# A change to a kernel

A Trainium2 kernel in raw Bass. Each change is traced through the code before it is run; then its result is given, and at the end why.

## The inputs

From the reference program:

~~~python
D_MODEL = 1024
BATCH = 1
SEQ = 512
DEPTH = 2
CTX_LEN = 256
GRID_W = 64
N_EVEN = (DEPTH + 1) // 2
N_ODD = DEPTH // 2
EPS = 1e-6
D_FOURIER = D_MODEL // 2
N_FOURIER_GROUPS = 4
FOURIER_GROUP_DIM = D_FOURIER // N_FOURIER_GROUPS
D_HYENA = D_MODEL // 2
HYENA_EMB_DIM = 33
HYENA_BANDS = (HYENA_EMB_DIM - 1) // 2
HYENA_FILTER_WIDTH = 64
HYENA_TARGET = 1e-2
HYENA_FAST_DECAY_PCT = 0.3
HYENA_SLOW_DECAY_PCT = 1.5
HYENA_MIN_DECAY = math.log(HYENA_TARGET) / HYENA_FAST_DECAY_PCT
HYENA_MAX_DECAY = math.log(HYENA_TARGET) / HYENA_SLOW_DECAY_PCT
MLA_HEADS = 16
Q_LORA_RANK = 256
KV_LORA_RANK = 128
QK_NOPE_DIM = 64
QK_ROPE_DIM = 32
V_HEAD_DIM = 64
QK_HEAD_DIM = QK_NOPE_DIM + QK_ROPE_DIM
ROPE_THETA = 10000.0
Q_BLOCK = 128
D_FF = 2816
N_MEM = 256
DA_HEADS = 4
DA_HEAD_DIM = 64
DA_V_DIM = 2 * DA_HEAD_DIM
DA_WIDTH = DA_HEADS * DA_V_DIM
HG_HEADS = 4
HG_DK = 128
HG_DV = 128
HG_WIDTH = HG_HEADS * HG_DV
HG_CHUNK = 64
HG_MIN_FORGET = 1e-20
MX_HEADS = 4
CONV_W = 3
def setup_inputs(seed=0):
    out = dict(first_inputs(seed))
    for name, value in second_inputs(seed + 1).items():
        if name != "x":
            out[name + "_2"] = value
    return out
def setup_inputs(seed=0):
    import zlib
    import numpy as np
    out = dict(_drawn_inputs(seed))
    spreads = {}
    factors = {'ctx': 3.252,
     'norm1': 7.996,
     'norm2': 33.733,
     'b_mod': 3.244,
     'ffn_conv_b': 64.0,
     'hy_conv_b': 8.0,
     'hy_filt_b1': 8.0,
     'hy_filt_b2': 8.0,
     'hy_filt_b3': 8.0,
     'hy_freq': 8.0,
     'mla_q_a_norm': 63.108,
     'mla_kv_a_norm': 64.0,
     'mla_q_norm': 58.258,
     'mla_k_norm': 64.0,
     'da_lambda_2': 3.129,
     'da_norm_g_2': 33.149,
     'hg_lb_fwd_2': 8.0,
     'hg_lb_bwd_2': 8.0,
     'hg_norm_g_2': 29.293,
     'conv_b_2': 6.651,
     'mem_2': 4.727,
     'w_mem_kv_2': 4.661}
    for name, (base, spread) in spreads.items():
        noise = np.random.default_rng([zlib.crc32(name.encode()), seed]).standard_normal(out[name].shape)
        drawn = base * np.exp(spread * noise) if base else spread * noise
        out[name] = __import__('jax').numpy.asarray(drawn.astype(out[name].dtype))
    for name, factor in factors.items():
        out[name] = (out[name] * factor).astype(out[name].dtype)
    return out
~~~

## The kernel

This version passes the check below. Parts that the changes do not touch are left out, as marked.

~~~python
import math
from contextlib import ExitStack
from functools import partial
import numpy as np
import concourse.bass as bass
from concourse import mybir
ALU = mybir.AluOpType
ACT = mybir.ActivationFunctionType
AX = mybir.AxisListType.X
F32 = mybir.dt.float32
F32R = mybir.dt.float32r
I32 = mybir.dt.int32
U8 = mybir.dt.uint8
D = 1024
S = 512
SC = 256
# ... lines 17 to 24 left out
NT = 8
# ... lines 26 to 43 left out
    def up(self, *key):
        self.n += 1
        if key:
            assert Steps.counted or key not in self.value, key
            self.value[key] = self.n
        return self.sem, 1
    def at(self, *key):
        if not Steps.counted:
            return self.sem, self.value.get(key, 0)
        return self.sem, self.value[key]
    def now(self):
        return self.sem, self.n
# ... lines 56 to 81 left out
        up = steps.up(*name)
# ... lines 83 to 85 left out
        before = self.former[key]
# ... lines 87 to 97 left out
    def wait_ge(self, sem, value):
        if value > self.met.get(id(sem), 0):
            self.met[id(sem)] = value
            self.e.wait_ge(sem, value)
# ... lines 102 to 116 left out
        self.copy, self.activation, self.mul = e.copy, e.activation, e.mul
# ... lines 118 to 143 left out
        at = self.beside.setdefault(self.n, [])
        if name not in at:
            at.append(name)
    def ap(self, r):
        src, parts, n = self.order[r]
        return self.tile[0:parts, r % SLOTS, 0:n]
# ... lines 150 to 152 left out
        up = steps.up(*name)
# ... lines 154 to 161 left out
class Linear:
    def __init__(self, ring, name):
        self.ring, self.name, self.groups = ring, name, []
# ... lines 165 to 171 left out
    def rows(self, src, n0, n1, kt, per=8, k0=0, kind="n"):
        for n in range(n0, n1):
# ... lines 174 to 177 left out
def last_of(gen):
    for _ in gen:
        pass
def program(nc, dr, out):
    ctx = ExitStack()
    with ctx:
        def sb(name, shape, dt=F32):
            return ctx.enter_context(nc.sbuf_tensor(name, shape, dt))
        def sem(name):
            return ctx.enter_context(nc.semaphore(name))
        X = sb("X", [128, 8, S])
        CX = sb("CX", [128, 8, SC])
        ringt = sb("ring", [128, SLOTS, SLOT])
# ... lines 191 to 197 stand in the diff
        masks = sb("masks", [128, 5 * 128], U8)
        T = sb("T", [128, NT, 512])
        WH = sb("WH", [128, SPLITS, SLOT], F32R)
        WL = sb("WL", [128, SPLITS, SLOT], F32R)
        base = (nc.sbuf_base + 31) // 32 * 32
        slab = sb("slab", [128, ARENA + 8])
# ... lines 204 to 206 left out
        HC = nc.alloc_sbuf_tensor_at("HC", [128, 8, 2, SC], F32R, offset=base + 4 * 20480)
        PS = [ctx.enter_context(nc.psum_tensor(f"ps{i}", [128, 512], F32)) for i in range(8)]
        bank = Banks()
        ring = Ring(ringt, [sem(f"ring{i}_landed") for i in range(SLOTS)])
        works = {}
        for w_ in ("split", "mod", "norm", "lin", "filt", "four", "hyena", "ffn", "mla", "att", "turn", "da", "mem",
                   "hgrn", "start"):
            works[w_] = Work(sem, w_)
        split, mod, nm, lin, filt, four = (works[x] for x in ("split", "mod", "norm", "lin", "filt", "four"))
        hy, fw, mla, att, trn, da, mem, hg, st0 = (works[x] for x in ("hyena", "ffn", "mla", "att", "turn", "da", "mem",
                                                                     "hgrn", "start"))
        lds = {}
        for x in ("pv", "ident", "x", "cx", "rows", "masks", "pos", "invf", "z", "fw", "rope", "mem0", "mem1"):
            lds[x] = (sem(f"{x}_landed"), 16)
        def ps(*key):
            return PS[bank.place[key]]
        def col(name, i, parts=128):
            return pv[0:parts, PCOLS[name] + i:PCOLS[name] + i + 1]
        def buf(off, *dims):
            n = 1
            for d in dims:
                n *= d
            assert off + n <= ARENA, (off, n)
            a = AR[:, off:off + n]
            if len(dims) == 2:
                a = a.rearrange("p (a b) -> p a b", a=dims[0])
            elif len(dims) == 3:
                a = a.rearrange("p (a b c) -> p a b c", a=dims[0], b=dims[1])
            return a
# ... lines 236 to 276 left out
        def cast_to(act, upto):
            while ring.cast <= min(upto, len(ring.splits) - 1):
# ... lines 279 to 285 left out
                act.copy(WH[:, p % SPLITS, 0:n], ring.ap(r)).then_inc(*split.a.up("high", p))
# ... lines 287 to 295 left out
        def linear_pe(pe, L, ins, beside=None, groups=None):
            for g in L.groups if groups is None else groups:
                streams = ins(g)
                bs = [bank.take(L.name, g.key, i) for i in range(len(streams))]
                for p, k0, k1 in g.units:
                    assert ring.next() == p
                    pe.wait_ge(*split.g.at("low", p))
                    for k in range(k0, k1):
# ... lines 304 to 314 left out
                        for i, (get, N, ready) in enumerate(streams):
                            m = pe.matmul(PS[bs[i]][:, 0:N], low, get(k)[0], False, k == g.kt - 1)
# ... lines 317 to 319 left out
        def token_pe(pe, L, g, ready, beside=None):
            bs = [bank.take(L.name, g.key, t) for t in range(4)]
            for p, k0, k1 in g.units:
                assert ring.next() == p
                pe.wait_ge(*split.g.at("low", p))
                for k in range(k0, k1):
# ... lines 326 to 330 left out
                    for t in range(4):
# ... lines 332 to 334 left out
                        pe.matmul(PS[bs[t]][:, :], xh[:, tt], high, k == 0, False)
                        pe.matmul(PS[bs[t]][:, :], xh[:, tt], low, False, False)
                        m = pe.matmul(PS[bs[t]][:, :], xl[:, tt], high, False, k == 7)
                m.then_inc(*split.pe.up("used", p))
                if beside is not None:
                    next(beside, None)
        def adaln_pe(pe, chunks):
            def turned(c):
                pe.wait_ge(*mod.a.at("row", c))
# ... lines 344 to 354 stand in the diff
                for q in range(4):
                    r = ring.raw(dr["w_mod"][c // 12][c % 12][q], 1024)
# ... lines 357 to 363 stand in the diff
                before = c
                yield
            turned(before)
        def adaln_a(act, chunks):
            for c in chunks:
# ... lines 369 to 375 stand in the diff
            def added(c):
                i, f = c // 12, c % 12
                at = PCOLS["b_mod"] + 48 * i + 4 * f
                dve.wait_ge(*mod.pe.at("turned", c))
                dve.tensor_tensor(mods[i][:, 4 * f:4 * f + 4, :],
                                  ps("mod_t", c)[:, 0:8].rearrange("p (a b) -> p a b", a=4),
                                  pv[:, at:at + 4].unsqueeze(2).to_broadcast([128, 4, 2]),
                                  ALU.add).then_inc(*bank.emptied(("mod_t", c), mod.v, "added", c))
            before = None
            for c in chunks:
                if before is not None:
                    added(before)
                before = c
                yield
            added(before)
        def scales_v(dve, i, name, part):
            dve.wait_ge(*mod.v.now())
            for s in range(2):
                d = sm[:, 80 + 8 * s:88 + 8 * s]
                dve.scalar_tensor_tensor(d, mods[i][:, part * 8:part * 8 + 8, s], 1.0,
                                         pv[:, PCOLS[name] + 8 * i:PCOLS[name] + 8 * i + 8],
                                         ALU.add, ALU.mult).then_inc(*nm.v.up())
        def squares_a(act, name, src, N, KT, waits=()):
            for k in range(KT):
# ... lines 400 to 403 left out
                act.activation(T[:, 2 + k % 4, 0:N], src(k), ACT.Square).then_inc(*nm.a.up("square", name, k))
        def squares_pe(pe, name, N, KT):
            b = bank.take("sum", name)
            pe.wait_ge(*bank.free("sum", name))
            for k in range(KT):
                pe.wait_ge(*nm.a.at("square", name, k))
                pe.matmul(PS[b][:, 0:N], ones[:, :], T[:, 2 + k % 4, 0:N], k == 0,
                          k == KT - 1).then_inc(*nm.pe.up("sum", name, k))
            nm.pe.mark("total", name)
        def total_pe(pe, name, acc, N, bname="sum"):
            b = bank.take(bname, name)
            pe.wait_ge(*bank.free(bname, name))
            pe.wait_ge(*nm.g.at("add", name, 7))
            pe.matmul(PS[b][:, 0:N], ones[:, :], T[:, acc, 0:N], True, True).then_inc(*nm.pe.up("total" if bname == "sum" else "mean", name))
        def gather_g(pool, name, k, acc, src, N, done):
            pool.wait_ge(*done)
            if k == 0:
                pool.tensor_copy(T[:, acc, 0:N], src).then_inc(*nm.g.up("add", name, k))
            else:
                pool.wait_ge(*nm.g.at("add", name, k - 1))
                pool.tensor_tensor(T[:, acc, 0:N], T[:, acc, 0:N], src, ALU.add).then_inc(*nm.g.up("add", name, k))
        def root_v(dve, name, N, DD, r, eps):
            dve.wait_ge(*nm.pe.at("total", name))
            dve.tensor_scalar(T[:, r, 0:N], ps("sum", name)[:, 0:N], 1.0 / DD, eps, ALU.mult,
                              ALU.add).then_inc(*bank.emptied(("sum", name), nm.v, "ms", name))
        def root_a(act, name, N, r):
            act.wait_ge(*nm.v.at("ms", name))
            act.activation(T[:, r, 0:N], T[:, r, 0:N], ACT.Sqrt).then_inc(*nm.a.up("root", name))
        def inverse_v(dve, name, N, r):
            dve.wait_ge(*nm.a.at("root", name))
            dve.reciprocal(T[:, r, 0:N], T[:, r, 0:N]).then_inc(*nm.v.up("inverse", name))
# ... lines 435 to 437 left out
        def mod_streams(name, i, part, gains):
            res = []
            for s in range(2):
                res.append(Stream(name + "xc"[s], lambda k, s=s: xs[s][:, k, :], (S, SC)[s],
                                  lambda k, s=s: sm[:, 80 + 8 * s + k:81 + 8 * s + k],
                                  lambda k, s=s: mods[i][:, part * 8 + k, s:s + 1], halves[s], r=s))
            return res
        def part_items(sts):
            return [(k, s) for k in range(8) for s in range(len(sts))]
        def in_pool(k, inplace):
            return k % 2 == 1 and not inplace
        def part_d(sts, j, k, s, inplace):
            return sts[s].src(k) if inplace else T[:, 2 + j % 4, 0:sts[s].N]
        def parts_v(dve, name, sts, inplace=False):
            items = part_items(sts)
            nst = len(sts)
            def low(j):
                k, s = items[j]
                if in_pool(k, inplace):
                    return
                hi, lo = sts[s].parts(k)
                dve.wait_ge(*nm.a.at("high", name, j))
                dve.scalar_tensor_tensor(lo, part_d(sts, j, k, s, inplace), sts[s].bias(k), hi, ALU.add,
                                         ALU.subtract).then_inc(*nm.v.up("low", name, j))
            for q in sts:
                dve.wait_ge(*nm.v.at("inverse", q.name))
            for j, (k, s) in enumerate(items):
                if j >= 4 and not inplace:
                    dve.wait_ge(*(nm.g if in_pool(items[j - 4][0], inplace) else nm.v).at("low", name, j - 4))
                q = sts[s]
                dve.scalar_tensor_tensor(part_d(sts, j, k, s, inplace), q.src(k), q.gain(k), T[:, q.r, 0:q.N], ALU.mult,
                                         ALU.mult).then_inc(*nm.v.up("scaled", name, j))
                if j >= nst:
                    low(j - nst)
            for j in range(len(items) - nst, len(items)):
                low(j)
        def parts_a(act, name, sts, inplace=False):
            items = part_items(sts)
            for j, (k, s) in enumerate(items):
                q, d = sts[s], part_d(sts, j, k, s, inplace)
                act.wait_ge(*nm.v.at("scaled", name, j))
                if in_pool(k, inplace):
                    act.activation(d, d, ACT.Identity, bias=q.bias(k)).then_inc(*nm.a.up())
                    act.wait_ge(*nm.a.now())
                    act.copy(q.parts(k)[0], d).then_inc(*nm.a.up("high", name, j))
                else:
                    act.activation(q.parts(k)[0], d, ACT.Identity, bias=q.bias(k)).then_inc(*nm.a.up("high", name, j))
            if inplace:
                for j, (k, s) in enumerate(items):
                    q, d = sts[s], part_d(sts, j, k, s, inplace)
                    act.wait_ge(*nm.v.at("low", name, j))
                    act.activation(d, d, ACT.Identity, bias=q.bias(k)).then_inc(*nm.a.up("kept", name, k))
        def parts_g(pool, name, sts):
            for j, (k, s) in enumerate(part_items(sts)):
                if in_pool(k, False):
                    hi, lo = sts[s].parts(k)
                    pool.wait_ge(*nm.a.at("high", name, j))
                    pool.tensor_tensor(lo, part_d(sts, j, k, s, False), hi,
# ... lines 496 to 506 stand in the diff
                root_a(act, q.name, q.N, q.r)
            parts_a(act, name, sts)
        def centre_pe(pe, q):
            squares_pe(pe, q.name, S, 8)
        def centre_v(dve, q):
            for k in range(8):
                dve.wait_ge(*nm.a.at("mean", q.name))
                dve.tensor_tensor(X[:, k, :], X[:, k, :], T[:, 1, :], ALU.subtract).then_inc(*nm.v.up("off", q.name, k))
            root_v(dve, q.name, S, D, 0, LN_EPS)
            inverse_v(dve, q.name, S, 0)
        def centre_a(act, q):
            act.wait_ge(*nm.pe.at("mean", q.name))
            act.mul(T[:, 1, :], ps("mean", q.name)[:, :], 1.0 / D).then_inc(
                *bank.emptied(("mean", q.name), nm.a, "mean", q.name))
            for k in range(8):
# ... lines 522 to 524 left out
                act.activation(T[:, 2 + k % 4, :], X[:, k, :], ACT.Square).then_inc(*nm.a.up("square", q.name, k))
            root_a(act, q.name, S, 0)
        def residual_v(dve, L, g, n, part, layer, nst):
            for s in range(nst):
                d = xs[s][:, n, :]
                dve.wait_ge(*split.pe.at("used", g.last))
                dve.scalar_tensor_tensor(d, ps(L.name, g.key, s)[:, 0:(S, SC)[s]],
                                         mods[layer][:, part * 8 + n, s:s + 1], d, ALU.mult, ALU.add).then_inc(
                    *bank.emptied((L.name, g.key, s), lin.v, "res", L.name, g.key, s))
        def residual_a(act, L, g, n, sums):
            for s, name in enumerate(sums):
                j = n * len(sums) + s
                act.wait_ge(*lin.v.at("res", L.name, g.key, s))
                if j >= 2:
                    act.wait_ge(*nm.g.at("add", sums[(j - 2) % len(sums)], (j - 2) // len(sums)))
# ... lines 540 to 561 left out
        def conv_v(dve, steps, a_steps, name, key, dst, src, N, w0, w2):
            dve.wait_ge(*a_steps.at("conv", *name))
            dve.scalar_tensor_tensor(dst[:, 1:N], src[:, 0:N - 1], w0, dst[:, 1:N], ALU.mult,
                                     ALU.add).then_inc(*steps.up())
            dve.wait_ge(*steps.now())
            dve.scalar_tensor_tensor(dst[:, 0:N - 1], src[:, 1:N], w2, dst[:, 0:N - 1], ALU.mult,
                                     ALU.add).then_inc(*bank.emptied(key, steps, "conv", *name))
        def sine_v(dve, name, dst, src, k, quarter):
            dve.wait_ge(*filt.v.now())
            dve.tensor_scalar(k, src, 1.0 / TWO_PI, 0.25 * quarter, ALU.mult, ALU.add).then_inc(*filt.v.up())
            dve.wait_ge(*filt.v.now())
            dve.tensor_scalar(k, k, MAGIC, None, ALU.add).then_inc(*filt.v.up())
# ... lines 574 to 576 left out
            dve.scalar_tensor_tensor(dst, k, -C1, src, ALU.mult, ALU.add).then_inc(*filt.v.up())
            dve.wait_ge(*filt.v.now())
            dve.scalar_tensor_tensor(dst, k, -C2, dst, ALU.mult, ALU.add).then_inc(*filt.v.up())
            dve.wait_ge(*filt.v.now())
            dve.scalar_tensor_tensor(dst, k, -C3, dst, ALU.mult, ALU.add).then_inc(*filt.v.up())
            if quarter:
                dve.wait_ge(*filt.v.now())
                dve.tensor_scalar(dst, dst, 0.5 * math.pi * quarter, None, ALU.add).then_inc(*filt.v.up())
            dve.wait_ge(*filt.v.now())
            dve.tensor_scalar(dst, dst, 3.1415925, -3.1415925, ALU.min, ALU.max).then_inc(*filt.v.up("angle", *name))
        def filter_pe(pe):
            pe.wait_ge(*lds["z"])
            pe.wait_ge(*lds["fw"])
# ... lines 590 to 601 left out
        def filter_v(dve):
            fq = col("filt", 0, 64)
            for li in range(3):
                for h, (c0, c1) in enumerate(HALF):
                    dve.wait_ge(*filt.pe.at("layer", li, h))
                    dve.tensor_scalar(za[0:64, c0:c1], ps("filt", li, h)[0:64, 0:c1 - c0], col("filt", 1 + li, 64), fq,
                                      ALU.add, ALU.mult).then_inc(*bank.emptied(("filt", li, h), filt.v))
# ... lines 609 to 612 left out
            dve.wait_ge(*lds["pos"])
            dve.wait_ge(*lds["invf"])
            dve.tensor_copy(sm[:, 76:80], sm[:, 64:68].bitcast(I32)).then_inc(*filt.v.up())
# ... lines 616 to 633 left out
        def in_pe(pe, beside):
            sts = mod_streams("n0", 0, 0, "norm1")
            linear_pe(pe, L_in, lambda g: [(halves[s], (S, SC)[s], parts_done("n0", sts, s)) for s in range(2)], beside)
            next(beside, None)
        def in_a(act, beside):
            for g in L_in.groups:
# ... lines 640 to 642 left out
                for s, N in enumerate((S, SC)):
                    act.wait_ge(*split.pe.at("used", g.last))
                    o = ps(L_in.name, n, s)[:, 0:N]
                    if n < 4:
                        act.copy(in_dst(n, s), o).then_inc(*bank.emptied((L_in.name, n, s), lin.a, "in", n, s))
# ... lines 648 to 700 left out
        def four_evict(eng, copy, steps, s, odd):
            L, LT = ((S, 4), (SC, 2))[s]
            ab = buf(O_HP, LT, 4, 256)
            for t in range(LT):
                eng.wait_ge(*four.pe.at("a", s, t, odd))
                copy(ab[:, t, 2 * odd:2 * odd + 2, :], ps("fa", s, t, odd)[:, :].rearrange("p (a b) -> p a b", a=2)).then_inc(
                    *bank.emptied(("fa", s, t, odd), steps, "a", s, t))
            for g in (odd, odd + 2):
                eng.wait_ge(*four.pe.at("b", s, LT - 1))
                copy(fbuf(O_U, g, s), ps("fb", s, g)[:, 0:L]).then_inc(*bank.emptied(("fb", s, g), steps, "b", s, g))
# ... lines 711 to 792 left out
        def hyena_v(dve, s, side):
# ... lines 794 to 800 left out
            for t in range(LT):
                r = hyena_decay.get((s, t), 0)
                dve.wait_ge(*ring.landed(r))
                for d in range(2):
# ... lines 805 to 809 left out
                    dve.tensor_tensor(T[:, h, :], ps("h", s, t, d)[:, :], ring.ap(r), ALU.mult).then_inc(*up)
                    if (d, t) == (1, 0):
                        dve.wait_ge(*hy.v.now())
                        dve.memset(T[0:1, h, :], 0.0).then_inc(*hy.v.up())
# ... lines 814 to 816 left out
                dve.tensor_tensor(hp[:, t, :], T[:, h, :], T[:, h + 1, :], ALU.add).then_inc(*hy.v.up())
                dve.tensor_tensor(hm[:, t, :], T[:, h, :], T[:, h + 1, :], ALU.subtract).then_inc(
# ... lines 819 to 822 left out
            for f in range(LT):
# ... lines 824 to 847 left out
                dve.tensor_tensor(Y[:, 2 * f + 1, :], HR, HI, ALU.add).then_inc(*hy.v.up())
# ... lines 849 to 854 left out
            for c in range(4):
                dve.wait_ge(*hy.pe.at("idft", s, LT - 1))
                dve.scalar_tensor_tensor(T[:, c, 0:L], fbuf(O_VV, c, s), col("hy_bias", c), ps("idft", s, c)[:, 0:L],
                                         ALU.mult, ALU.add).then_inc(*bank.emptied(("idft", s, c), hy.v))
                dve.wait_ge(*hy.v.now())
                dve.tensor_tensor(fbuf(O_X0, c, s), T[:, c, 0:L], fbuf(O_X0, c, s), ALU.mult).then_inc(
                    *hy.v.up("out", s, c))
        def hyena_a(act, s, side):
            L, LT = ((S, 4), (SC, 2))[s]
            for t in range(1, LT, 2):
                act.wait_ge(*hy.pe.at("ut", s, t))
                act.copy(ut[:, t, :], ps("ut", s, t)[:, :]).then_inc(*bank.emptied(("ut", s, t), hy.a))
# ... lines 867 to 869 left out
            for t in range(LT):
                for d in range(2):
# ... lines 872 to 874 left out
                    act.activation(T[:, 4 + d, :], T[:, 2 * (t % 2) + d, :], ACT.Abs).then_inc(
# ... lines 876 to 888 left out
        def out_a(act):
            act.wait_ge(*hy.pe.at("idft", 1, 1))
            for k in range(8):
                for s in range(2):
# ... lines 893 to 896 left out
                    act.copy(halves[s](k)[0], y_of(k, s)).then_inc(*trn.a.up("y", k, s))
# ... lines 898 to 932 left out
        def ffn_a(act, L, cw, cb, val_conv, down_a):
            slots = 8 if L.nst == 2 else 12
            for g in L.groups:
# ... lines 936 to 951 left out
                for s in range(L.nst):
# ... lines 953 to 956 left out
                    else:
# ... lines 958 to 961 left out
                        act.copy(hidden(L, n, s)[0], d).then_inc(*fw.a.up("high", L.name, n, s))
# ... lines 963 to 1024 left out
        KT = [buf(9408, 4, 768), buf(16192, 4, 768)]
# ... lines 1026 to 1037 left out
        def low_rank_pe(pe):
            sts = mod_streams("n2", 1, 0, "norm1")
# ... lines 1040 to 1060 left out
        def low_rank_a(act):
            for g in L_a.groups:
# ... lines 1063 to 1066 left out
                for s in range(1 + (g.key == 2)):
                    dst = aq[:, g.key, :] if g.key < 2 else ckv[:, 0:512] if s == 0 else ckv[:, 512:768]
                    act.copy(dst, ps(L_a.name, g.key, s)[:, 0:(S, SC)[s]]).then_inc(
# ... lines 1070 to 1381 left out
        def mla_out_a(act):
            for k in range(8):
                act.wait_ge(*trn.pe.at("o", k))
                act.copy(hx(k)[0], ps("o", k)[:, :]).then_inc(*trn.a.up("o", k))
# ... lines 1386 to 1401 left out
        def plus_v(dve, L, g, n, first, kept):
# ... lines 1403 to 1405 left out
            if first:
                dve.wait_ge(*nm.a.at("kept", kept, n))
                dve.scalar_tensor_tensor(X[:, n, :], X[:, n, :], ALPHA, o, ALU.mult, ALU.add).then_inc(*up)
            else:
                dve.tensor_tensor(X[:, n, :], X[:, n, :], o, ALU.add).then_inc(*up)
# ... lines 1411 to 1443 left out
        def tok_a(act, l):
            for g in L_tok[l].groups:
                cast_to(act, g.last + 2)
                for t in range(4):
                    act.wait_ge(*split.pe.at("used", g.last))
                    act.copy((qt, kt_, vt)[g.key][:, t, :], ps(L_tok[l].name, g.key, t)[:, :]).then_inc(
                        *bank.emptied((L_tok[l].name, g.key, t), da.a, "tok", l, g.key, t))
            cast_to(act, g.last + 3)
            for h in range(4):
                act.wait_ge(*da.pe.at("turn", l, h, 1))
                act.copy(kT2[:, h, :], ps("qk", l, h, 1)[:, :]).then_inc(
# ... lines 1455 to 1457 left out
        def tok_v(dve, l):
# ... lines 1459 to 1478 left out
            dve.tensor_reduce(sm[:, 76:78], lp, AX, ALU.add).then_inc(*da.v.up("lam sums", l))
# ... lines 1480 to 1482 left out
            dve.tensor_scalar(sm[:, 78:79], sm[:, 78:79], -lam_init, None, ALU.add).then_inc(*da.v.up("lam", l))
# ... lines 1484 to 1512 left out
        def da_v(dve, l, stage, i):
            s8 = st[:, (i % 4) * 8:(i % 4) * 8 + 8]
            if stage == 1:
                for d in range(2):
                    dve.wait_ge(*da.pe.at("scores", l, i, d))
                    dve.tensor_reduce(s8[:, d:d + 1], ps("ds", l, i, d)[:, :], AX, ALU.max).then_inc(*da.v.up())
                dve.wait_ge(*da.v.now())
                dve.tensor_scalar(s8[:, 2:4], s8[:, 0:2], -0.125, None, ALU.mult).then_inc(*da.v.up("max", l, i))
            elif stage == 2:
# ... lines 1522 to 1528 left out
                dve.scalar_tensor_tensor(P0[:, i % 3, :], P1[:, i % 3, :], s8[:, 7:8], P0[:, i % 3, :], ALU.mult,
                                         ALU.add).then_inc(*da.v.up("mixed", l, i))
        def da_a(act, l, stage, i):
# ... lines 1532 to 1542 left out
            elif stage == 3:
# ... lines 1544 to 1546 left out
                act.copy(PT2[:, i % 2, :], ps("dt", l, i)[:, :]).then_inc(
                    *bank.emptied(("dt", l, i), da.a, "flip", l, i))
            elif stage == 4:
                h = i // 4
                act.wait_ge(*da.pe.at("values", l, i))
                act.copy(MIXD[:, i % 4, h * 128:h * 128 + 128], ps("dv", l, i)[:, 0:128]).then_inc(
                    *bank.emptied(("dv", l, i), da.a, "out", l, i))
        def mem_pe(pe, l, ready):
            for n in range(4):
                b = bank.take("mk", l, n)
                pe.wait_ge(*bank.free("mk", l, n))
                pe.wait_ge(*lds[f"mem{l}"])
# ... lines 1559 to 1579 left out
        def mem_a(act, l):
            for n in range(4):
                act.wait_ge(*mem.pe.at("mk", l, n))
                act.copy(mk[:, n, :], ps("mk", l, n)[:, 0:SC]).then_inc(*bank.emptied(("mk", l, n), mem.a))
                yield
            for t in range(2):
                act.wait_ge(*mem.pe.at("mv", l, 3))
                act.copy(mv[:, t, :], ps("mv", l, t)[:, :]).then_inc(*bank.emptied(("mv", l, t), mem.a))
            yield
            for g in L_mq[l].groups:
                cast_to(act, g.last + 2)
                act.wait_ge(*split.pe.at("used", g.last))
                act.copy(mq[g.key - 12], ps(L_mq[l].name, g.key, 0)[:, :]).then_inc(
# ... lines 1593 to 1651 left out
        def bounds_v(dve, l):
            for d, name in enumerate(("hg_lb_fwd_2", "hg_lb_bwd_2")):
# ... lines 1654 to 1661 left out
                dve.tensor_tensor(m, e0, e1, ALU.add).then_inc(*hg.v.up())
# ... lines 1663 to 1671 left out
                else:
                    dve.tensor_tensor(lb, e0, e1, ALU.add).then_inc(*hg.v.up())
# ... lines 1674 to 1676 left out
                dve.tensor_scalar(sm[:, 168 + 4 * d:172 + 4 * d], lb, -1.0, 1.0, ALU.mult, ALU.add).then_inc(*hg.v.up())
# ... lines 1678 to 1681 left out
        def gates_v(dve, l):
            for n in range(8):
                d, h = n // 4, n % 4
                dve.wait_ge(*hg.a.at("sigmoid", l, n))
                dve.tensor_scalar(FG[:, n, :], FG[:, n, :], sm[:, 168 + n:169 + n], sm[:, 160 + n:161 + n], ALU.mult,
                                  ALU.add).then_inc(*hg.v.up())
# ... lines 1688 to 1690 left out
                dve.tensor_scalar(K2[:, n, :], FG[:, n, :], -1.0, 1.0, ALU.mult, ALU.add).then_inc(
# ... lines 1692 to 1694 left out
                if d:
                    dve.wait_ge(*hg.v.at("K", l, 0, n))
                    dve.tensor_tensor(KD[:, h, :], K2[:, h, :], K2[:, n, :], ALU.add).then_inc(*hg.v.up("KD", l, h))
# ... lines 1698 to 1715 left out
        def recur_in_a(act, l):
# ... lines 1717 to 1727 left out
            for g in L_hv[l].groups:
                for q in range(4):
                    cast_to(act, g.units[q][0] + 2)
                for t in range(4):
                    act.wait_ge(*split.pe.at("used", g.last))
                    up = bank.emptied((L_hv[l].name, g.key, t), hg.a, "tok", l, g.key, t)
                    if g.key == 3:
                        act.copy(vi[:, t, :], ps(L_hv[l].name, g.key, t)[:, :]).then_inc(*up)
# ... lines 1736 to 1759 left out
        def equal_a(act, l, h):
            act.wait_ge(*hg.pe.at("equal", l, h))
            act.copy(DG[:, h, :], ps("eq", l, h)[:, :]).then_inc(*bank.emptied(("eq", l, h), hg.a, "equal", l, h))
# ... lines 1763 to 1807 left out
        def level_a(act, l, lev, h):
# ... lines 1809 to 1816 left out
            if lev == 7:
                act.copy(AC[:, h, :], o).then_inc(*up)
# ... lines 1819 to 1854 left out
        def far_a(act, l, h):
            for side in range(2):
                act.wait_ge(*hg.pe.at("far", l, h, side))
                act.copy(AD[:, h, 512 * side:512 * side + 512], ps("far", l, h, side)[:, :]).then_inc(
# ... lines 1859 to 1922 left out
        def mix_a(act, l):
            act.wait_ge(*hg.v.at("mix", l, 3))
            act.wait_ge(*hg.pe.at("out", l, 3))
            for x in range(3):
                for k in range(4):
                    act.wait_ge(*trn.pe.at("mix", l, x, k))
                    act.copy(mixed(4 * x + k)[0], ps("mix", l, x, k)[:, :]).then_inc(*trn.a.up("mix", l, x, k))
# ... lines 1930 to 1940 left out
        def mix_g(pool, l, name):
            for g in L_mix[l].groups:
                rest_to(pool, g.last + 2)
                gather_g(pool, name, g.key, 6, X[:, g.key, :], S, lin.v.at("res", L_mix[l].name, g.key, 0))
# ... lines 1945 to 1952 left out
        def ffb_g(pool, L, name):
            def down(pool, L, g):
                if is_final(L, g):
                    gather_g(pool, name, g.key[1], 6, X[:, g.key[1], :], S, lin.v.at("res", L.name, g.key, 0))
            ffn_g(pool, L, down)
        ln_in = ln_stream("ln_in", "ln_in_g_2", "ln_in_b_2", 0)
        ln_1 = [ln_stream(f"ln1_{l}", "ln1_g_2", "ln1_b_2", 8 * l) for l in range(2)]
        ln_2 = [ln_stream(f"ln2_{l}", "ln2_g_2", "ln2_b_2", 8 * l) for l in range(2)]
# ... lines 1961 to 1975 stand in the diff
                hyena_pe(pe, s, side)
            last_of(side)
            out_pe(pe)
            sts = mod_streams("n1", 0, 3, "norm2")
            ffn_pe(pe, L_ffn0, lambda s: parts_done("n1", sts, s))
            total_pe(pe, "n2x", 6, S)
            total_pe(pe, "n2c", 7, SC)
# ... lines 1983 to 1986 left out
            sts = mod_streams("n3", 1, 3, "norm2")[0:1]
            ffn_pe(pe, L_ffn1, lambda s: parts_done("n3", sts, s))
            ring.here("mem0")
            ln_pe(pe, ln_in)
            for l in range(2):
# ... lines 1992 to 1999 left out
                if l == 0:
                    ring.here("mem1")
                mix_pe(pe, l)
                ln_pe(pe, ln_1[l])
                ready1 = parts_done(ln_1[l].name, [ln_1[l]], 0, True)
                ffn_pe(pe, L_ffb[l], lambda s: ready1)
# ... lines 2006 to 2021 stand in the diff
                hyena_v(dve, s, side)
            last_of(side)
            out_v(dve)
            scales_v(dve, 0, "norm2", 4)
            norm_v(dve, "n1", mod_streams("n1", 0, 3, "norm2"))
            ffn1_v(dve, L_ffn0)
            scales_v(dve, 1, "norm1", 1)
            norm_v(dve, "n2", mod_streams("n2", 1, 0, "norm1"))
# ... lines 2030 to 2033 left out
            norm_v(dve, "n3", mod_streams("n3", 1, 3, "norm2")[0:1])
# ... lines 2035 to 2046 left out
                ffb_v(dve, l, ln_1[l].name)
                if l == 0:
                    ln_v(dve, ln_2[l])
            centre_v(dve, ln_2[1])
            dve.wait_ge(*nm.v.now())
            for k in range(8):
                dve.scalar_tensor_tensor(X[:, k, :], X[:, k, :], col("ln2_g_2", 8 + k), T[:, 0, :], ALU.mult,
# ... lines 2054 to 2072 stand in the diff
                hyena_a(act, s, side)
            last_of(side)
            out_a(act)
            norm_a(act, "n1", mod_streams("n1", 0, 3, "norm2"))
            ffn1_a(act, L_ffn0, ["n2x", "n2c"])
            norm_a(act, "n2", mod_streams("n2", 1, 0, "norm1"))
# ... lines 2079 to 2081 left out
            norm_a(act, "n3", mod_streams("n3", 1, 3, "norm2")[0:1])
# ... lines 2083 to 2096 left out
                ffb_a(act, l)
                if l == 0:
                    ln_a(act, ln_2[l])
            centre_a(act, ln_2[1])
            for k in range(8):
                act.wait_ge(*nm.v.at("last", k))
# ... lines 2103 to 2108 stand in the diff
            in_g(pool)
            out_g(pool)
            parts_g(pool, "n1", mod_streams("n1", 0, 3, "norm2"))
            ffn1_g(pool, L_ffn0, ["n2x", "n2c"])
            parts_g(pool, "n2", mod_streams("n2", 1, 0, "norm1"))
            low_rank_g(pool)
            mla_out_g(pool)
            parts_g(pool, "n3", mod_streams("n3", 1, 3, "norm2")[0:1])
# ... lines 2117 to 2121 left out
                rest_to(pool, g.last + 3)
                recur_in_g(pool, l)
                none_ = Nothing()
                recurrence(none_, lambda lev, h: level_g(pool, l, lev, h), none_, none_, lambda h: iter(()))
                mix_g(pool, l, ln_1[l].name)
                ffb_g(pool, L_ffb[l], ln_2[l].name)
# ... lines 2128 to 2140 stand in the diff
                        sp.dma_start(wf[0:64, :], dr["filt_w"]).then_inc(*lds["fw"])
                    elif name == "rope":
                        sp.wait_ge(*nm.v.at("small"))
                        sp.dma_start(tabs, dr["rope1f"].rearrange("p (a b) -> p a b", a=4)).then_inc(*lds["rope"])
                    elif name == "mem0":
                        sp.wait_ge(*lin.v.at("res", "ffn1", (1, 7), 0))
                        sp.dma_start(CX[:, :, :], dr["memT"]).then_inc(*lds["mem0"])
                    else:
                        sp.wait_ge(*hg.pe.at("out", 0, 3))
                        sp.wait_ge(*hg.v.at("mix", 0, 3))
                        sp.dma_start(CX[:, :, :], dr["memT"]).then_inc(*lds["mem1"])
                if r < len(ring.order):
                    src, parts, n = ring.order[r]
                    if r >= SLOTS:
                        sp.wait_ge(*ring.freed[r - SLOTS])
                    sp.dma_start(ring.ap(r), src).then_inc(ring.landed(r)[0], 16)
            for k in range(8):
                sp.wait_ge(*nm.a.at("last", k))
            sp.dma_start(out, X[:, :, :]).then_inc(*s_out)
            sp.wait_ge(*s_out)
# ... lines 2161 to 2189 left out
def constants():
# ... lines 2191 to 2224 left out
        N = 2 * L
# ... lines 2226 to 2241 left out
    masks = m.transpose(1, 0, 2).reshape(128, 5 * 128)
# ... lines 2243 to 2245 left out
def kernel(**inputs):
# ... lines 2247 to 2257 left out
        K, N = w.shape[-2:]
# ... lines 2259 to 2262 left out
        K, N = w.shape[-2:]
# ... lines 2264 to 2309 left out
    arrays, dr = {}, {}
    for name, v in arr.items():
        v = _np.ascontiguousarray(v)
        arrays[f"in_{name}"] = v
        dr[name] = nc.dram_tensor(f"in_{name}", v.shape, _mybir.dt.from_np(v.dtype), kind="ExternalInput").ap()
# ... lines 2315 to 2319 left out
~~~

## The check

Each version is built for the chip and then run in the instruction-level simulator with its race detector on. The run must end, and the outputs must be finite and agree with the reference within bounds. A version can fail by a data race, a semaphore race, a deadlock, NaN or inf, wrong values, a read of memory that it has not written, or a refusal by the build. The simulator fills memory that was never written with NaN and refuses most reads of bytes that still belong to an earlier tile.

## Change 1, to the kernel above

~~~diff
--- before.py
+++ after.py
@@ -191,7 +191,8 @@
         pv = sb("pv", [128, NP])
         rows = sb("rows", [128, NROW])
         mods = [sb("mod0", [128, 48, 2]), sb("mod1", [128, 48, 2])]
-        cs = sb("cs", [128, 8, 2])
+        cs = sb("cs", [128, 8, 32])
+        pick = sb("pick", [128, 2])
         sm = sb("sm", [128, 256])
         ident = sb("ident", [128, 128])
         ones = sb("ones", [128, 128])
@@ -344,11 +345,12 @@
                 b = bank.take("mod_t", c)
                 pe.wait_ge(*bank.free("mod_t", c))
                 for j in range(4):
-                    m = pe.transpose(PS[b][:, 2 * j:2 * j + 2], T[0:2, 6 + c % 2, j * 128:j * 128 + 128],
-                                     ident[0:2, 0:2])
+                    m = pe.matmul(PS[b][:, 2 * j:2 * j + 2], T[:, 6 + c % 2, j * 128:j * 128 + 128], pick[:, :], True,
+                                  True)
                 m.then_inc(*mod.pe.up("turned", c))
             before = None
             pe.wait_ge(*mod.a.at("cond"))
+            pe.wait_ge(*mod.v.at("pick"))
             for c in chunks:
                 b = bank.take("mod", c)
                 pe.wait_ge(*bank.free("mod", c))
@@ -357,7 +359,8 @@
                     pe.wait_ge(*ring.landed(r))
                     for j in range(2):
                         k = 2 * q + j
-                        m = pe.matmul(PS[b][0:2, :], cs[:, k, :], ring.ap(r)[:, j * 512:j * 512 + 512], k == 0, k == 7)
+                        o = PS[b][32 * (k % 4):32 * (k % 4) + 32, :]
+                        m = pe.matmul(o, cs[:, k, :], ring.ap(r)[:, j * 512:j * 512 + 512], k < 4, k >= 4)
                     m.then_inc(*ring.frees(r, mod.pe, "row", c, q))
                 if before is not None:
                     turned(before)
@@ -369,7 +372,7 @@
                 act.wait_ge(*mod.pe.at("row", c, 3))
                 if c >= 2:
                     act.wait_ge(*mod.pe.at("turned", c - 2))
-                act.copy(T[0:2, 6 + c % 2, :], ps("mod", c)[0:2, :]).then_inc(
+                act.copy(T[:, 6 + c % 2, :], ps("mod", c)[:, :]).then_inc(
                     *bank.emptied(("mod", c), mod.a, "row", c))
                 yield
         def adaln_v(dve, chunks):
@@ -496,11 +499,13 @@
                                        ALU.subtract).then_inc(*nm.g.up("low", name, j))
         def parts_done(name, sts, s, inplace=False):
             return lambda k: [(nm.g if in_pool(k, inplace) else nm.v).at("low", name, k * len(sts) + s)]
-        def norm_v(dve, name, sts):
+        def roots_v(dve, sts):
             for q in sts:
                 root_v(dve, q.name, q.N, D, q.r, EPS)
             for q in sts:
                 inverse_v(dve, q.name, q.N, q.r)
+        def norm_v(dve, name, sts):
+            roots_v(dve, sts)
             parts_v(dve, name, sts)
         def norm_a(act, name, sts):
             for q in sts:
@@ -1961,15 +1966,14 @@
         ins_of = [ln_in, ln_2[0]]
         def tensor(pe):
             pe.wait_ge(*lds["ident"])
+            pe.wait_ge(*st0.g.at("ones"))
+            for x in (("n0x", S), ("n0c", SC)):
+                squares_pe(pe, *x, 8)
             last_of(adaln_pe(pe, range(0, 4)))
             ring.here("inputs")
             ring.ask(SPLITS)
-            pe.wait_ge(*st0.g.at("ones"))
-            for x in (("n0x", S), ("n0c", SC)):
-                squares_pe(pe, *x, 8)
-            last_of(adaln_pe(pe, range(4, 8)))
             in_pe(pe, filter_pe(pe))
-            side = adaln_pe(pe, range(8, 16))
+            side = adaln_pe(pe, range(4, 16))
             for s in range(2):
                 four_pe(pe, s)
             for s in range(2):
@@ -2006,16 +2010,20 @@
                 ln_pe(pe, ln_2[l])
         def vector(dve):
             dve.wait_ge(*lds["pv"])
-            last_of(adaln_v(dve, range(0, 4)))
+            dve.wait_ge(*lds["ident"])
+            dve.tensor_reduce(pick[:, :], ident[:, :].rearrange("p (g s) -> p s g", g=4)[:, 0:2, :], AX,
+                              ALU.add).then_inc(*mod.v.up("pick"))
             dve.wait_ge(*lds["masks"])
             dve.tensor_copy(masks[:, :], buf(20480, 640).bitcast(I32)).then_inc(*st0.v.up("masks"))
+            sts = mod_streams("n0", 0, 0, "norm1")
+            roots_v(dve, sts)
+            last_of(adaln_v(dve, range(0, 4)))
             scales_v(dve, 0, "norm1", 1)
-            norm_v(dve, "n0", mod_streams("n0", 0, 0, "norm1"))
-            last_of(adaln_v(dve, range(4, 8)))
+            parts_v(dve, "n0", sts)
             in_v(dve, filter_v(dve))
             lin.v.mark("in end")
             dve.wait_ge(*filt.a.at("sine", "sin"))
-            side = adaln_v(dve, range(8, 16))
+            side = adaln_v(dve, range(4, 16))
             for s in range(2):
                 four_v(dve, s)
             for s in range(2):
@@ -2054,19 +2062,22 @@
                                          ALU.mult).then_inc(*nm.v.up("last", k))
         def scalar(act):
             act.wait_ge(*lds["pv"])
+            act.wait_ge(*st0.g.at("zero"))
             act.activation(cs[:, :, 0], pv[:, PCOLS["c"]:PCOLS["c"] + 8], ACT.Silu).then_inc(*mod.a.up())
             act.activation(cs[:, :, 1], pv[:, PCOLS["c_ctx"]:PCOLS["c_ctx"] + 8], ACT.Silu).then_inc(*mod.a.up("cond"))
-            last_of(adaln_a(act, range(0, 4)))
             act.wait_ge(*lds["x"])
             squares_a(act, "n0x", lambda k: X[:, k, :], S, 8)
             act.wait_ge(*lds["cx"])
             squares_a(act, "n0c", lambda k: CX[:, k, :], SC, 8, [nm.pe.at("sum", "n0x", 7)])
-            norm_a(act, "n0", mod_streams("n0", 0, 0, "norm1"))
+            sts = mod_streams("n0", 0, 0, "norm1")
+            for q in sts:
+                root_a(act, q.name, q.N, q.r)
+            last_of(adaln_a(act, range(0, 4)))
+            parts_a(act, "n0", sts)
             cast_to(act, SPLITS - 1)
-            last_of(adaln_a(act, range(4, 8)))
             in_a(act, filter_a(act))
             lin.a.mark("in end")
-            side = adaln_a(act, range(8, 16))
+            side = adaln_a(act, range(4, 16))
             for s in range(2):
                 four_a(act, s)
             for s in range(2):
@@ -2103,6 +2114,7 @@
                 act.activation(X[:, k, :], X[:, k, :], ACT.Identity, bias=col("ln2_b_2", 8 + k)).then_inc(
                     *nm.a.up("last", k))
         def gpsimd(pool):
+            pool.memset(cs[:, :, :], 0.0).then_inc(*st0.g.up("zero"))
             pool.memset(ones[:, :], 1.0).then_inc(*st0.g.up("ones"))
             parts_g(pool, "n0", mod_streams("n0", 0, 0, "norm1"))
             rest_to(pool, SPLITS - 1)
@@ -2128,13 +2140,13 @@
         def sync(sp):
             sp.dma_start(pv[:, :], dr["pv"]).then_inc(*lds["pv"])
             sp.dma_start(ident[:, :], dr["ident"]).then_inc(*lds["ident"])
+            sp.dma_start(X[:, :, :], dr["xT"]).then_inc(*lds["x"])
+            sp.dma_start(CX[:, :, :], dr["ctxT"]).then_inc(*lds["cx"])
+            sp.dma_start(buf(20480, 640).bitcast(I32), dr["masks"]).then_inc(*lds["masks"])
             for r in range(len(ring.order) + 1):
                 for name in ring.beside.get(r, ()):
                     if name == "inputs":
-                        sp.dma_start(X[:, :, :], dr["xT"]).then_inc(*lds["x"])
-                        sp.dma_start(CX[:, :, :], dr["ctxT"]).then_inc(*lds["cx"])
                         sp.dma_start(rows[:, :], dr["rows"]).then_inc(*lds["rows"])
-                        sp.dma_start(buf(20480, 640).bitcast(I32), dr["masks"]).then_inc(*lds["masks"])
                         sp.dma_start(sm[:, 64:68].bitcast(I32), dr["pos"]).then_inc(*lds["pos"])
                         sp.dma_start(sm[:, 68:76], dr["invf2"]).then_inc(*lds["invf"])
                         sp.dma_start(zin[0:33, :], dr["zT"]).then_inc(*lds["z"])
~~~

### Trace

1. The hunks in order.
 - Allocation: `cs` grows from `[128, 8, 2]` to `[128, 8, 32]`; `pick [128, 2]` is new.
 - `adaln_pe`: the transposes become matmuls against `pick`; there is a new wait on `mod.v` "pick"; the row matmuls write 32-partition quadrants of the "mod" bank, with flags `k < 4` and `k >= 4`.
 - `adaln_a`: the copy to `T[:, 6 + c % 2, :]` covers 128 partitions instead of 2.
 - `norm_v` is split into `roots_v` and `parts_v`.
 - `tensor`: the squares come first; adaln chunks 4..7 join the side generator.
 - `vector`: `pick` is built; the order is masks, roots, adaln 0..3, `scales_v`, `parts_v`.
 - `scalar`: a wait on "zero"; squares and roots come before adaln 0..3.
 - `gpsimd`: a zero memset of `cs`, semaphore `st0.g`.
 - `sync`: the X, CX and masks loads move ahead of the ring.

2. `cs` and its zero fill. Are columns 2..31 defined before PE reads them? `pool.memset(cs[:, :, :], 0.0)` raises "zero" to 1, and "ones" becomes 2. ACT waits for "zero" before its two Silu writes, and PE waits for "cond" before the first row matmul. All 32 columns are written and ordered. The growth is 960 bytes plus `pick`, which is small.

3. `pick`. DVE waits for `lds["ident"]`, then reduces `ident` viewed as `p s g` over g, for s = 0 and 1. `pick[p, s]` is the sum over g of `ident[p, 32g + s]`, so it is 1 at p = s, 32+s, 64+s and 96+s. PE waits on `mod.v.at("pick")` before the chunk loop, and "pick" is the first count of `mod.v`. The shape `[128, 2]` matches the reduction's output. Closed by that wait.

4. Row matmuls. For k = 0 the output is partitions 0:32 with start; k = 3 gives 96:128 with start; k = 4 returns to 0:32 without start; k = 7 returns to 96:128 with stop. Does the start at k = 1 clear the bits of k = 0? The Trainium skill's PSUM page limits the cleared region to the bank times the quadrants written, so quadrant 0 keeps its bits and k = 4 adds. The TensorE page allows outputs at 0/32/64/96 as column tiles. Operands are F32 on both sides. Each quadrant g holds products g and g+4. Closed.

5. Turning. For j = 0, `T[:, 6 + c % 2, 0:128]` is stationary and `pick` is moving: out[m, s] sums rows s, 32+s, 64+s and 96+s, which completes the sum over k = 0..7. Rows from zero columns of `cs` are finite zeros with weight 0. All 128 rows of T come from `act.copy(T[:, 6 + c % 2, :], ps("mod", c)[:, :])`, and every quadrant was written. The starts for j = 1..3 clear bits but not data, and nothing accumulates there. Columns 0:8 are all written before "turned". Values are right.

6. T slots. The squares use 2..5, the roots 0 and 1, adaln 6 and 7, the parts 2..5. `parts_v` writes slots 2..5 after "inverse", which follows "total", so the squares have been consumed. The wider copy hits the same slots as before, guarded by the wait on `turned` of c-2. Partitions 2..127 of slots 6 and 7 could conflict only with an access that avoids partitions 0 and 1; none is printed.

7. Startup order across engines. PE: ident, ones, squares. ACT: Silu, X, squares, CX squares, roots, adaln. DVE: pick, masks, roots, adaln. The roots need "total" from PE, which needs ident, ones and the ACT squares; `root_a` needs "ms", which DVE issues before adaln. No cycle. The masks staging at 20480 shares bytes with HC, but its copy still precedes every "scaled" increment that lets ACT write HC.

8. Side generator, 12 chunks instead of 8. Gate part 2 comes from chunks 4 and 5, used in the residual after `last_of(side)`. The points where `side` is advanced inside hyena are left out, so their interleaving is not decided here.

9. `norm_v` split, on DVE. Formerly: `scales_v`, then `root_v`, `inverse_v`, then `parts_v`. `scales_v` writes `sm[:, 80 + 8 * s:88 + 8 * s]` and calls `.then_inc(*nm.v.up())`. "ms" and "inverse" then took higher counts on `nm.v`, so `dve.wait_ge(*nm.v.at("inverse", q.name))` also covered the writes to `sm`. Does it now?

10. Counts after the change, for the printed increments. `roots_v` gives ms n0x = 1, ms n0c = 2, inverse n0x = 3, inverse n0c = 4. `adaln_v` counts on `mod.v`. `scales_v` then gives 5 for `sm[:, 80:88]` and 6 for `sm[:, 88:96]`. `parts_v` waits for 3 and 4, both below 5, and its next instruction is j = 0: `dve.scalar_tensor_tensor(..., q.src(k), q.gain(k), ...)` with gain `sm[:, 80:81]`, written at count 5. j = 1 reads `sm[:, 88:89]`, written at count 6.

11. Could another wait cover it? `scales_v` itself begins with `dve.wait_ge(*mod.v.now())`, which precedes its writes and so does not cover them. In `parts_v`, `j >= 4` is the first further wait before a scaled write, and `low(0)` comes after the instruction of j = 2; it waits for `nm.a` "high" 0, which depends on "scaled" 0. So j = 0, 1 and 2 read `sm` with nothing between them and the writes.

12. Is queue order enough? The Trainium skill's VectorE page says the drain does not make a same-engine read-after-write safe, with a `[P,1]` scalar operand as its measured example. It also says that one intervening DVE op removed the stale read, and here one instruction lies between the write and the read in both pairs (scales s = 1 before j = 0, then j = 0 before j = 1). That concerns observed values; it is no semaphore ordering. The kernel waits on its own DVE counts around such pairs, as in `dve.wait_ge(*steps.now())` of `conv_v`. For this pair that wait vanished with the reorder.

13. Other calls. `norm_v` for n1, n2 and n3 still runs the roots after `scales_v` or later, so "inverse" covers the gains there. Only n0 is exposed.

14. Weighing. The certain fault is the gain read in `parts_v` of n0, unordered against `scales_v`, met in the first norm on every schedule. The undecided side interleaving comes later and ranks below it. The new matmul arithmetic holds. The forecast is that the race detector reports two accesses to `sm` that nothing orders.

Verdict before the run: it fails with a data race (chance of passing: 8 in 100).

### Result

The version failed with a data race.

~~~text
RaceCondition: Single-core race (core 0)
READ(sm) without proper synchronization with prior op WRITE(sm) which is DVE instruction #11, but this READ is only synchronized with DVE instructions through #10.
Prior Instruction I-18214 : DVE TensorScalarPtr wait:S[mod_vector]>=5 out=[dt.float32@sm_set+80:[[256, 128], [1, 8]]] in=[dt.float32@mod0_set+16:[[96, 128], [2, 8]], 1, dt.float32@pv_set+16:[[827, 128], [1, 8]]] op0=AluOpType.add reverse0=False op1=AluOpType.mult reverse1=False apply_transpose=False is_tensor_scalar_addr=False is_scalar_tensor_tensor=True is_tensor_tensor_scan=False negate_second_output=False  update:S[norm_vector]++1
Current Instruction I-18218 : DVE TensorScalarPtr wait:S[norm_vector]>=4 out=[dt.float32@T_set+1024:[[4096, 128], [1, 512]]] in=[dt.float32@X_set:[[4096, 128], [1, 512]], dt.float32@sm_set+80:[[256, 128], [1, 1]], dt.float32@T_set:[[4096, 128], [1, 512]]] op0=AluOpType.mult reverse0=False op1=AluOpType.mult reverse1=False apply_transpose=False is_tensor_scalar_addr=False is_scalar_tensor_tensor=True is_tensor_tensor_scan=False negate_second_output=False  update:S[norm_vector]++1
~~~

## Trying a fix

Steps 9 to 11 found this: I-18214 is the `scales_v` write of `sm+80`, DVE instruction #11; I-18218 is `parts_v`'s j = 0 read, waiting only for `norm_vector` 4. A wait for count 6, placed between the calls, covers both gain writes and leaves the reorder intact.

~~~diff
--- before.py
+++ after.py
@@ -2020,4 +2020,5 @@
             last_of(adaln_v(dve, range(0, 4)))
             scales_v(dve, 0, "norm1", 1)
+            dve.wait_ge(*nm.v.now())
             parts_v(dve, "n0", sts)
             in_v(dve, filter_v(dve))
~~~

After `scales_v` the count `nm.v.now()` is 6, so both gain columns are complete before the first scaled write. Both increments come from instructions ahead of the wait, so it cannot block on itself, and no count or space changes. What remains is whatever the race hid: the quadrant matmuls in the simulator, and the twelve side chunks, whose interleaving in left-out lines may meet a bank or slot conflict. Passing is likely. Chance of passing: 81 in 100.

The patched version passed the check.

The pass confirms that the one added wait closes the race on `sm` in the simulator; the patched version was not run on a chip. The patch cures the fault: the wait covers both writes whose results `parts_v` reads as gains, and the reorder stays. The end of `scales_v` would be another place. No run tested the hunks of change 1 singly.

## Why change 1 failed

The deciding rule, from the message and the code, is that a DVE read of an earlier DVE write needs a wait or an explicit drain that orders it after that write; a wait does so if it reaches the write's count, or a later count that follows from it.

Before the change `scales_v` took counts 1 and 2 of `nm.v`, and "inverse" took 5 and 6. The "inverse" waits in `parts_v` therefore covered the gains too.

The VectorE page's stale `[P,1]` scalar was measured between consecutive ops; one op intervenes here, so harm on a chip is unclear.

The trace in hindsight. The forecast was right, and by the true cause. Steps 9 to 11 decided it. Step 11 is wrong to call `j >= 4` the first further wait before a scaled write, since the wait in `low(0)` precedes the scaled write of j = 3; its list of j = 0, 1 and 2 still holds.

Step 12 is false in "that wait vanished with the reorder". The "inverse" waits still stand; only their counts fell below those of the gains.

Step 13 covers n3, whose place after its `scales_v` is in left-out lines. Step 7's overlap of the mask staging with HC rests on the left-out definition of `AR`.

The patched version's pass settles, for the simulator, the quadrant accumulation, `pick` and the side interleaving left open in step 8.

To carry over. When instructions of one engine that count on one semaphore are reordered, recount the semaphore: a wait that covered an earlier write only because its count was higher may no longer reach that write.
